# A change to a kernel

A Trainium2 kernel in raw Bass. Each change is traced through the code before it is run; then its result is given, and at the end why.

## The inputs

From the reference program:

~~~python
D_MODEL = 1024
BATCH = 1
SEQ = 256
DEPTH = 1
GRID_W = 64
CTX_LEN = 256
N_BRANCH = 3
D_BR = D_MODEL // 2
HY_ORDER = 2
HY_BANDS = 16
HY_POS_DIM = 1 + 2 * HY_BANDS
HY_FILTER_HID = 64
HY_DECAY_SLOW = 3.07
HY_DECAY_FAST = 15.35
FN_GROUPS = 4
FN_GROUP_W = D_BR // FN_GROUPS
ML_HEADS = 4
ML_HD = D_BR // ML_HEADS
ML_CHUNK = 128
ML_FGATE_LO = 3.0
ML_FGATE_HI = 6.0
P_HY = 3 * D_BR
P_FN = D_BR
P_ML = 4 * D_BR
P_MLG = 4 * ML_HEADS
P_GATE = N_BRANCH * D_MODEL
OFF_FN = P_HY
OFF_ML = OFF_FN + P_FN
OFF_MLG = OFF_ML + P_ML
OFF_GATE = OFF_MLG + P_MLG
P_TOT = OFF_GATE + P_GATE
MOE_GROUPS = 4
MOE_PER_GROUP = 4
MOE_EXPERTS = MOE_GROUPS * MOE_PER_GROUP
MOE_TOPK = 2
EXPERT_HID = D_MODEL // 4
EPS = 1e-6
DEPTH_2 = 2
HEAD_DIM = 64
D_MIX = D_MODEL
A_HEADS = (3 * D_MIX) // (8 * HEAD_DIM)
A_WIDTH = A_HEADS * HEAD_DIM
IDX_HEADS = 4
IDX_DIM = HEAD_DIM
DSA_TOPK_MAX = 256
B_HEADS = D_MIX // (4 * HEAD_DIM)
B_QK_DIM = HEAD_DIM // 2
B_WIDTH = B_HEADS * HEAD_DIM
def setup_inputs(seed=0):
    out = dict(first_inputs(seed))
    for name, value in second_inputs(seed + 1).items():
        if name != "x":
            out[name + "_2"] = value
    return out
def setup_inputs(seed=0):
    import zlib
    import numpy as np
    out = dict(_drawn_inputs(seed))
    spreads = {}
    factors = {'norm1_w': 3.059,
     'norm2_w': 5.322,
     'hy_f_freq': 3.845,
     'ml_conv_b': 8.0,
     'ml_norm_w': 5.69,
     'moe_rg_b': 8.0,
     'moe_re_b': 8.0,
     'diff_lambda_2': 3.7,
     'diff_subln_2': 8.0,
     'g_attn_2': 6.464,
     'g_ffn_2': 5.451,
     'g_final_2': 5.578}
    for name, (base, spread) in spreads.items():
        noise = np.random.default_rng([zlib.crc32(name.encode()), seed]).standard_normal(out[name].shape)
        drawn = base * np.exp(spread * noise) if base else spread * noise
        out[name] = __import__('jax').numpy.asarray(drawn.astype(out[name].dtype))
    for name, factor in factors.items():
        out[name] = (out[name] * factor).astype(out[name].dtype)
    return out
~~~

## The kernel

This version passes the check below. Parts that the changes do not touch are left out, as marked.

~~~python
import math
from contextlib import ExitStack
import concourse.bass as bass
import numpy as np
from concourse import mybir
F32 = mybir.dt.float32
I32 = mybir.dt.int32
ALU = mybir.AluOpType
ACT = mybir.ActivationFunctionType
AX = mybir.AxisListType
P = 128
T = 256
# ... lines 13 to 158 left out
CAP, NB = 96, 3
# ... lines 160 to 240 left out
def build(nc, A, blob_in, out):
    with ExitStack() as ctx:
# ... lines 243 to 245 left out
        def sem(name):
            if name not in sems:
                sems[name] = ctx.enter_context(nc.semaphore(name))
            return sems[name]
# ... lines 250 to 278 left out
        flags = sb("flags", [P, 2], I32)
        rt = sb("rt", [P, NT, 96])
# ... lines 281 to 285 left out
        ang = rt[:, :, :].rearrange("p b n -> p (b n)")[:, 0:96].rearrange("p (a b n) -> p a b n", a=4, b=NT)
        lamj = rt[:, 1, 0:32]
# ... lines 288 to 294 left out
        ps = ctx.enter_context(nc.psum_tensor("ps", [P, 8, 512], F32))
# ... lines 296 to 348 left out
        rows_of = {name: nc.dram_tensor(f"rows_{name}", ((MOE_JOBS[name] - 1) * CAP, D), F32).ap() for name in MOE_JOBS}
# ... lines 350 to 449 left out
        def _(pool):
# ... lines 451 to 473 left out
            for i, name in enumerate(("moe1", "moe2")):
                pool.wait_ge(sem("flag"), i + 1)
                over = pool.value_load(flags[P - 1:P, i:i + 1], min_val=0, max_val=1)
# ... lines 477 to 489 left out
        def _(pe):
# ... lines 491 to 911 left out
            def moe_mm(name, i):
                steps, jobs, (gu, dn) = moe_steps(name), MOE_JOBS[name], PLAN[name]
                final = len(MOE_WIDTHS[name]) - 1
                sel, selT, ye = region(R_SE, NT, CAP), region(R_ST, T)[0:CAP], region(R_YE, D)[0:CAP]
                he, actT, actT8 = region(R_HE, 2, KD, CAP), region(R_MT, 2, 4, T), region(R_MT, 8, T)
# ... lines 917 to 923 left out
                pe.wait_ge(sem("flag"), i + 1)
                over = pe.value_load(flags[P - 1:P, i:i + 1], min_val=0, max_val=1)
# ... lines 926 to 947 left out
                def gather(j, x0):
                    pe.wait_ge(sem(f"{name}_sel"), j + 1)
                    for k in range(KD):
                        for b in range(NT):
                            last = mm(ps[:, x0 + k // 4, (k % 4) * CAP:(k % 4 + 1) * CAP], xn2[:, b, k * P:(k + 1) * P], sel[:, b, :],
                               start=b == 0, stop=b == NT - 1)
                    if j == jobs - 1:
                        for b in range(NT):
                            last = nc.tensor.transpose(ps[0:CAP, x0 + 2, b * P:(b + 1) * P], sel[:, b, :], ident)
                    if name == "moe1" and j == 0:
                        pe.wait_ge(sem("weighted"), 1)
# ... lines 959 to 998 left out
                def large_weights():
                    pe.wait_ge(sem("weighted"), i + 1)
# ... lines 1001 to 1005 left out
                    last.then_inc(sem(f"{name}_sel"), 1)
                    pe.wait_ge(sem(f"{name}_sel"), 3)
# ... lines 1008 to 1159 left out
        def _(act):
# ... lines 1161 to 1329 left out
            def moe_silu(name, i):
                act.wait_ge(sem("flag"), i + 1)
                over = act.value_load(flags[P - 1:P, i:i + 1], min_val=0, max_val=1)
# ... lines 1333 to 1335 left out
                he, sg, ye = region(R_HE, 2, KD, CAP), region(R_MG, 8, T), region(R_YE, D)
                def he_in(j, x0):
                    act.wait_ge(sem(f"{name}_gathered"), j + 1)
                    for k in range(KD // 2, KD):
                        last = ac(he[:, j % 2, k, :], ps[:, x0 + k // 4, (k % 4) * CAP:(k % 4 + 1) * CAP], ACT.Identity,
                                  bias=mod[:, 24 + k:25 + k], scale=ga[:, 8 + k:9 + k])
                    last.then_inc(sem(f"{name}_he"), 1)
                def small():
                    he_in(0, 3)
                    for s in range(len(steps) + 1):
# ... lines 1346 to 1355 left out
                        if s and steps[s - 1][1] == final:
# ... lines 1357 to 1364 left out
                            if j < jobs - 1:
                                act.wait_ge(sem(f"{name}_ye"), 2 * (j + 1))
                                act.dma_start(rows_of[name][j * CAP:(j + 1) * CAP, :], ye[0:CAP, :]).then_inc(sem(f"{name}_stored"), 16)
# ... lines 1368 to 1405 left out
            for b in range(NT):
                ac(rt[:, b, 24:28], rt[:, b, 0:4], ACT.Exp, bias=rt[:, b, 28:29], accum_out=rt[:, b, 29:30])
            ac(rt[:, :, 31:32], rt[:, :, 30:31], ACT.Exp).then_inc(sem("rt_exp"), 1)
# ... lines 1409 to 1463 left out
            ac(rt[:, :, 31:32], rt[:, :, 30:31], ACT.Exp).then_inc(sem("rt_exp"), 1)
# ... lines 1465 to 1467 left out
        def _(dve):
# ... lines 1469 to 1648 left out
            v.tensor_scalar(z[:, ZQ:ZQ + 4, :], z[:, ZQ:ZQ + 4, :], float(P) ** -0.5, None, ALU.mult).then_inc(sem("ml_ready"), 1)
# ... lines 1650 to 1863 left out
            def both(a, n):
                return rt[:, :, a:a + n]
            def first_of(dst, val, m, n):
                v.tensor_tensor(both(64, n), both(val, n), bc(both(m, 1), P, NT, n), ALU.is_equal)
                fence()
                for b in range(NT):
                    v.tensor_tensor_scan(rt[:, b, 72:72 + n], rt[:, b, 64:64 + n], const("zero")[:, 0:n], 0.0, ALU.add, ALU.add)
                fence()
                v.scalar_tensor_tensor(both(dst, n), both(72, n), 1.0, both(64, n), ALU.is_equal, ALU.mult)
                fence()
            def top2(val, n):
                v.tensor_reduce(both(32, 1), both(val, n), AX.X, ALU.max)
                fence()
                first_of(48, val, 32, n)
                v.scalar_tensor_tensor(both(80, n), both(48, n), TAKEN, both(val, n), ALU.mult, ALU.add)
                fence()
                v.tensor_reduce(both(33, 1), both(80, n), AX.X, ALU.max)
                fence()
                first_of(56, 80, 33, n)
            def top2_weights(n, scale, dst):
                v.tensor_scalar(both(34, 1), both(31, 1), 1.0, None, ALU.add)
                fence()
                v.reciprocal(both(35, 1), both(34, 1))
                fence()
                if scale:
                    v.tensor_tensor(both(35, 1), both(35, 1), both(scale, 1), ALU.mult)
                    fence()
                v.tensor_tensor(both(36, 1), both(35, 1), both(31, 1), ALU.mult)
                v.tensor_tensor(both(64, n), both(48, n), bc(both(35, 1), P, NT, n), ALU.mult)
                fence()
                for b in range(NT):
                    v.scalar_tensor_tensor(dst[:, b], rt[:, b, 56:56 + n], rt[:, b, 36:37], rt[:, b, 64:64 + n], ALU.mult, ALU.add)
                fence()
            def router1():
                dve.wait_ge(sem("router_mm"), 2)
                v.tensor_tensor(both(0, 20), ps[:, 3, T:T + 64].rearrange("p (b n) -> p b n", b=NT)[:, :, 0:20],
                                bc(rb1[:, :].unsqueeze(1), P, NT, 20), ALU.add)
                fence()
                v.tensor_reduce(both(38, 1), both(0, 4), AX.X, ALU.max)
                fence()
                v.tensor_scalar(both(28, 1), both(38, 1), -1.0, None, ALU.mult)
                first_of(40, 0, 38, 4)
                v.tensor_copy(msk[:, :, 0:G1], both(40, 4)).then_inc(sem("masks"), 1)
                for b in range(NT):
                    v.tensor_tensor(rt[:, b, 64:80].rearrange("p (g e) -> p g e", g=4), rt[:, b, 4:20].rearrange("p (g e) -> p g e", g=4),
                                    bc(rt[:, b, 40:44].unsqueeze(2), P, 4, 4), ALU.mult)
                fence()
                for b in range(NT):
                    v.tensor_reduce(rt[:, b, 44:48], rt[:, b, 64:80].rearrange("p (g e) -> p e g", g=4), AX.X, ALU.add)
                fence()
                top2(44, 4)
                v.tensor_tensor(both(30, 1), both(33, 1), both(32, 1), ALU.subtract).then_inc(sem("rt_max"), 1)
            def weights1():
                dve.wait_ge(sem("rt_exp"), 1)
                v.reciprocal(both(39, 1), both(29, 1))
                fence()
                top2_weights(4, 39, both(88, 4))
                for b in range(NT):
                    last = v.tensor_tensor(comb[:, b, 0:16].rearrange("p (g e) -> p g e", g=4), bc(rt[:, b, 88:92].unsqueeze(1), P, 4, 4),
                                           bc(rt[:, b, 40:44].unsqueeze(2), P, 4, 4), ALU.mult)
                last.then_inc(sem("weighted"), 1)
            def router2():
                dve.wait_ge(sem("router_mm"), 4)
                v.tensor_copy(both(0, E2), ps[:, 3, T:T + 64].rearrange("p (b n) -> p b n", b=NT)[:, :, 0:E2])
                fence()
                top2(0, E2)
                v.tensor_tensor(msk[:, :, :], both(48, E2), both(56, E2), ALU.add).then_inc(sem("masks"), 1)
                v.tensor_tensor(both(30, 1), both(33, 1), both(32, 1), ALU.subtract).then_inc(sem("rt_max"), 1)
            def weights2():
                dve.wait_ge(sem("rt_exp"), 2)
                top2_weights(E2, None, comb[:, :, 0:E2])
                v.memset(dn[:, 12:13], 0.0).then_inc(sem("weighted"), 1)
            ya = region(R_YA, NT, D)
            def chunk_act(n, cols=T):
                for hb in range(2):
                    dve.wait_ge(sem("gate_silu"), n - 1 + hb)
                    v.tensor_tensor(region(R_AT, 2, T)[:, hb, 0:cols], region(R_SG, 2, T)[:, hb, 0:cols],
                                    ps[:, hb, cols:2 * cols], ALU.mult).then_inc(sem("act_ready"), 1)
            def moe_act(name, i, between):
                steps, jobs, down_ = moe_steps(name), MOE_JOBS[name], PLAN[name][1]
                final = len(MOE_WIDTHS[name]) - 1
                iota = region(R_IOTA, P)
                v.tensor_tensor_scan(iota, const("ones"), const("ones"), 0.0, ALU.mult, ALU.add)
                dve.wait_ge(sem("counted"), i + 1)
                count = ps[:, 3, 128:160].rearrange("p (b n) -> p b n", b=NT)[:, :, 0:jobs]
# ... lines 1949 to 1955 stand in the diff
                he, sg, act_ = region(R_HE, 2, KD, CAP), region(R_MG, 8, T), region(R_MA, 8, T)
                actT, actT8 = region(R_MT, 2, 4, T), region(R_MT, 8, T)
                per_e = 4 if name == "moe1" else 1
                w_, w_all = region(R_MW, 2, NB * per_e), region(R_MW + 24, 8, per_e * jobs)
                def select(j):
                    for b in range(NT):
                        last = v.tensor_scalar(sel[:, b, :], iota[:, 0:CAP], slots[:, b, j:j + 1], None, ALU.is_equal)
                    last.then_inc(sem(f"{name}_sel"), 1)
                select(0)
                (weights1, weights2)[i]()
                dve.wait_ge(sem("flag"), i + 1)
                over = dve.value_load(flags[P - 1:P, i:i + 1], min_val=0, max_val=1)
                def he_in(j, x0):
                    dve.wait_ge(sem(f"{name}_gathered"), j + 1)
                    for k in range(KD // 2):
                        v.tensor_scalar(he[:, j % 2, k, :], ps[:, x0 + k // 4, (k % 4) * CAP:(k % 4 + 1) * CAP],
                                        ga[:, 8 + k:9 + k], mod[:, 24 + k:25 + k], ALU.mult, ALU.add)
                    if name == "moe1":
                        v.tensor_copy(w_[:, j % 2, :], ps[:, x0 + 2, T:T + NB * per_e])
                    if j == jobs - 1:
                        v.tensor_copy(selT, ps[0:CAP, x0 + 2, 0:T])
                    fence()
                    v.memset(dn[:, 4:5], 0.0).then_inc(sem(f"{name}_he"), 1)
                    if j + 1 < jobs:
                        select(j + 1)
                    fence()
                def index():
                    if name == "moe1":
                        hot = [msk[:, :, 0:jobs]]
                    else:
                        hot = [rt[:, :, 48:48 + jobs], rt[:, :, 56:56 + jobs]]
                    v.tensor_scalar(w_all[:, 0, 0:jobs], iota[:, 0:jobs], float(CAP), -float(CAP) - 1.0, ALU.mult, ALU.add)
                    fence()
                    v.tensor_tensor(pos[:, :, 0:jobs - 1], slots[:, :, 0:jobs - 1],
                                    bc(w_all[:, 0, 0:jobs - 1].unsqueeze(1), P, NT, jobs - 1), ALU.add)
                    fence()
                    for t_, h in enumerate(hot):
                        for b in range(NT):
                            v.tensor_tensor_reduce(w_all[:, 1, 0:jobs - 1], h[:, b, 0:jobs - 1], pos[:, b, 0:jobs - 1], 1.0, 0.0,
                                                   ALU.mult, ALU.add, rowx[:, 2 * t_ + b:2 * t_ + b + 1])
                            v.tensor_scalar(roww[:, 2 * t_ + b:2 * t_ + b + 1], h[:, b, jobs - 1:jobs], -1.0, 1.0, ALU.mult, ALU.add)
                            fence()
                            if name == "moe2":
                                v.tensor_tensor(roww[:, 2 * t_ + b:2 * t_ + b + 1], roww[:, 2 * t_ + b:2 * t_ + b + 1],
                                                rt[:, b, 35 + t_:36 + t_], ALU.mult)
                    n = NT * len(hot)
                    v.tensor_copy(rowi[:, 0:n], rowx[:, 0:n]).then_inc(sem(f"{name}_index"), 1)
                    fence()
                def small():
                    he_in(0, 3)
                    index()
                    for s in range(len(steps) + 1):
                        a0, x0 = 3 * (s % 2), 3 * ((s + 1) % 2)
                        if s < len(steps):
                            job, c, width = steps[s]
                            n = width // 4
                            if c == final and job + 1 < jobs:
                                he_in(job + 1, x0)
                            for t_ in range(NB):
                                dve.wait_ge(sem(f"{name}_silu"), NB * s + t_ + 1)
                                if name == "moe2":
                                    last = v.tensor_tensor(act_[:, t_, 0:n], sg[:, t_, 0:n], ps[:, a0 + t_, n:2 * n], ALU.mult)
                                for e in range(per_e if name == "moe1" else 0):
                                    h = slice(e * n // per_e, (e + 1) * n // per_e)
                                    i_ = per_e * t_ + e
                                    last = v.scalar_tensor_tensor(act_[:, t_, h], sg[:, t_, h], w_[:, job % 2, i_:i_ + 1],
                                                                  ps[:, a0 + t_, n + h.start:n + h.stop], ALU.mult, ALU.mult)
                                last.then_inc(sem(f"{name}_act"), 1)
                                fence()
                                v.transpose(actT[:, s % 2, t_, 0:n], act_[:, t_, 0:n]).then_inc(sem(f"{name}_actT"), 1)
                        if s and steps[s - 1][1] == final:
                            dve.wait_ge(used, down_[s - 1][-1][3])
                            if steps[s - 1][0]:
                                dve.wait_ge(sem(f"{name}_stored"), 16 * steps[s - 1][0])
                            for t_, q in ((t_, q) for t_ in range(NB) for q in (0, 1)):
                                last = v.tensor_copy(ye[32 * t_:32 * t_ + 32, q * 256:(q + 1) * 256],
                                                     ps[32 * q:32 * q + 32, 6 + t_ // 2, (t_ % 2) * 256:(t_ % 2 + 1) * 256])
                            last.then_inc(sem(f"{name}_ye"), 1)
                        if name == "moe2" and s == len(steps) - 2:
                            rows_in()
                    if name == "moe1":
                        dve.wait_ge(sem(f"{name}_rows"), 16 * NT * picked[name])
                    for b in range(NT):
                        dve.wait_ge(sem(f"{name}_spread"), 2 * b + 2)
                        rest = all_ps[:, b * D:(b + 1) * D]
                        if name == "moe1":
                            v.scalar_tensor_tensor(xn2[:, b, :], ya[:, b, :], roww[:, b:b + 1], rest, ALU.mult, ALU.add)
                            fence()
                            last = add_gated(b, 0, D, xn2[:, b, :], 1)
                        else:
                            v.scalar_tensor_tensor(xn2[:, b, :], rest, comb[:, b, jobs - 1:jobs], grow[:, 1, :], ALU.mult, ALU.mult)
                            fence()
                            last = v.tensor_tensor(x[:, b, :], x[:, b, :], xn2[:, b, :], ALU.add)
                        last.then_inc(sem("block_in"), 1)
                        between(b)
                def rows_in():
                    dve.wait_ge(sem(f"{name}_rows"), 16 * NT * picked[name])
                    for b in range(NT):
                        v.tensor_scalar(ya[:, b, :], ya[:, b, :], roww[:, b:b + 1], None, ALU.mult)
                    fence()
                    for b in range(NT):
                        v.scalar_tensor_tensor(ya[:, b, :], yb[:, b, :], roww[:, 2 + b:3 + b], ya[:, b, :], ALU.mult, ALU.add)
                    fence()
                    for b in range(NT):
                        add_gated(b, 0, D, ya[:, b, :], 1)
                    fence()
                def large_act(n, j, s):
                    dve.wait_ge(sem(f"{name}_silu"), n + 1)
                    w = steps[s][2] // 4
                    for t_ in range(8):
                        for e in range(per_e):
                            h = slice(e * w // per_e, (e + 1) * w // per_e)
                            last = v.scalar_tensor_tensor(act_[:, t_, h], sg[:, t_, h], w_all[:, t_, bass.ds(j * per_e + e, 1)],
                                                          ps[:, t_, w + h.start:w + h.stop], ALU.mult, ALU.mult)
                    last.then_inc(sem(f"{name}_act"), 1)
                    fence()
                def large_turn(s):
                    w = steps[s][2] // 4
                    v.transpose(actT8[:, :, 0:w], act_[:, :, 0:w]).then_inc(sem(f"{name}_actT"), 1)
                    fence()
                def large_add(n):
                    fence()
                    dve.wait_ge(sem(f"{name}_ye"), n + 1)
                    v.tensor_tensor(ya, ya, xn2, ALU.add)
                def large():
                    v.memset(ya, 0.0)
                    dve.wait_ge(sem(f"{name}_sel"), 1)
                    v.tensor_copy(w_all, ps[:, 0, 0:8 * per_e * jobs].rearrange("p (t n) -> p t n", t=8)).then_inc(sem(f"{name}_sel"), 1)
                    fence()
                    large_act(0, 0, 0)
                    large_turn(0)
                    n = len(MOE_WIDTHS[name])
                    with dve.Fori(0, jobs - 1) as j:
                        for s in range(1, n + 1):
                            large_act(j * n + s, j + s // n, s)
                            large_add(j * n + s - 1)
                            large_turn(s)
                    r = (jobs - 1) * n
                    for s in range(1, n):
                        large_act(r + s, jobs - 1, s)
                        large_add(r + s - 1)
                        large_turn(r + s)
                    large_add(r + n - 1)
                    fence()
                    for b in range(NT):
                        add_gated(b, 0, D, ya[:, b, :], 1).then_inc(sem("block_in"), 1)
                        between(b)
                with dve.If(over > 0):
                    large()
                with dve.Else():
                    small()
                fence()
            def first_scaled(b):
                fence()
                v.tensor_tensor(xn2[:, b, :], x[:, b, :], late[:, 0:D], ALU.mult)
                dve.wait_ge(sem("row_std"), 3 + 2 * b)
                v.reciprocal(st[:, 4 + b:5 + b], st[:, 2 + b:3 + b]).then_inc(sem("row_scaled"), 1)
                fence()
            def last_scaled(b):
                fence()
                v.tensor_tensor(xn2[:, b, :], x[:, b, :], late[:, D:2 * D], ALU.mult)
                if b:
                    last_rows(0)
            def last_rows(b):
                dve.wait_ge(sem("row_std"), 13 + b)
                v.reciprocal(st[:, 4 + b:5 + b], st[:, 2 + b:3 + b])
                fence()
                v.tensor_scalar(xn2[:, b, :], xn2[:, b, :], st[:, 4 + b:5 + b], None, ALU.mult).then_inc(sem("y_final"), 1)
            out_add("out1", 1, 1)
            norm_columns(3, hT, ga[:, 8:16], mod[:, 24:32])
            router1()
            dve.wait_ge(sem("late_in"), 32)
            moe_act("moe1", 0, first_scaled)
            ada_first(1, "ga0")
            ada_rest(1, "gf0")
            for b in range(NT):
                v.tensor_scalar(x[:, b, :], xn2[:, b, :], st[:, 4 + b:5 + b], None, ALU.mult)
                dve.wait_ge(sem("row_std"), 4 + 2 * b)
                fence()
                v.reciprocal(st[:, 12 + b:13 + b], st[:, 10 + b:11 + b])
                fence()
                v.tensor_scalar(xn2[:, b, :], x[:, b, :], st[:, 12 + b:13 + b], None, ALU.mult).then_inc(sem("normed"), 1)
            for l in range(2):
                norm_columns(4 + 2 * l, hT, ga, mod, 4 - 4 * l)
                gate_rows(l + 1)
                pj = region(R_PJ, NT, D_IN)
                spans = ((O_QA, A_H + 1, HD, 8, 0), (O_QI, 5, HD, 8, 0), (O_QB, 16, 32, 4, 8), (O_QC, 2 * C_H, HD, 8, 0))
                at = [R_SM + b * 1024 for b in range(NT)]
                for off, heads, w, half, f in spans:
                    end = off + heads * w
                    dve.wait_ge(sem("pj_in"), 6 * l + next(j for j, (c, n) in enumerate(IN2_COLS) if c + n >= end) + 1)
                    n, parts = heads * half, []
                    for b in range(NT):
                        heads_ = pj[:, b, off:end].rearrange("p (h n) -> p h n", n=w)
                        x1, x2 = heads_[:, :, 0:half], heads_[:, :, half:2 * half]
                        c_, s_ = (bc(t[:, b, f:f + half].unsqueeze(1), P, heads, half) for t in (cosn, sinn))
                        t_ = [region(at[b] + i * n, heads, half) for i in range(4)]
                        at[b] += 4 * n
                        for t, a_, w_ in zip(t_, (x1, x2, x2, x1), (c_, s_, c_, s_)):
                            v.tensor_tensor(t, a_, w_, ALU.mult)
                        parts.append((x1, x2, t_))
                    fence()
                    for x1, x2, t_ in parts:
                        v.tensor_tensor(x1, t_[0], t_[1], ALU.subtract)
                        last = v.tensor_tensor(x2, t_[2], t_[3], ALU.add)
                dve.wait_ge(sem("pj_in"), 6 * (l + 1))
                for b in range(NT):
                    last = v.tensor_scalar(wix[:, b, :], pj[:, b, O_WI:O_WI + 4], 0.5 * 0.125, None, ALU.mult)
                last.then_inc(sem("roped"), 1)
                fence()
# ... lines 2166 to 2175 left out
                tops = (top[:, :], rt[:, 0, 0:8])
# ... lines 2177 to 2195 left out
                for qb in range(NT):
                    v.tensor_scalar(sc[qb][1], sc[qb][0], TAKEN / 1.5, MASKED, ALU.is_gt, ALU.mult)
# ... lines 2198 to 2203 left out
                def mask_scores(j):
# ... lines 2205 to 2209 left out
                    scale = float(32 if br == "B" else HD) ** -0.5
# ... lines 2211 to 2328 left out
~~~

## The check

Each version is built for the chip and then run in the instruction-level simulator with its race detector on. The run must end, and the outputs must be finite and agree with the reference within bounds. A version can fail by a data race, a semaphore race, a deadlock, NaN or inf, wrong values, a read of memory that it has not written, or a refusal by the build. The simulator fills memory that was never written with NaN and refuses most reads of bytes that still belong to an earlier tile.

## Change 1, to the kernel above

~~~diff
--- before.py
+++ after.py
@@ -1949,7 +1949,7 @@
                 v.tensor_reduce(rt[:, 0, 64:65], count[:, NT - 1, :], AX.X, ALU.max)
                 v.tensor_tensor(slots[:, :, 0:jobs], count, msk[:, :, 0:jobs], ALU.mult)
                 fence()
-                v.tensor_scalar(flags[:, i:i + 1], rt[:, 0, 64:65], float(CAP), None, ALU.is_gt).then_inc(sem("flag"), 1)
+                v.tensor_scalar(flags[:, i:i + 1], rt[:, 0, 64:65], float(10), None, ALU.is_gt).then_inc(sem("flag"), 1)
                 sel, selT, ye = region(R_SE, NT, CAP), region(R_ST, T)[0:CAP], region(R_YE, D)
                 yb = region(R_YB, NT, D)
                 pos, rowx, roww = region(R_ROW, NT, E2), region(R_ROW + 16, 4), region(R_ROW + 20, 4)
~~~

### Trace

1. The diff has one hunk with one line. In `moe_act`, the immediate compared with `rt[:, 0, 64:65]` falls from `float(CAP)` = 96 to 10. The result goes to `flags[:, i:i + 1]`, with the same `.then_inc(sem("flag"), 1)`. No shape, buffer, bank or increment changes. `CAP`, the `sel` widths and `rows_of` stay as they were.

2. Legality: the instruction keeps its operands. Only an fp32 immediate differs, which the Trainium skill describes as the normal form of a Vector scalar constant. This closes.

3. Which way does the branch go? The flag is read at partition 127 by `value_load(flags[P - 1:P, i:i + 1], ...)` after `wait_ge(sem("flag"), i + 1)`, on Pool, PE, ACT and DVE alike. The line above the changed one takes the maximum of `count[:, NT - 1, :]` over the jobs. The matmul that forms `count` is left out; its use as slot numbers in `slots = count * msk` shows a running count, so the last token's row holds the totals. For moe1, `msk` is the first-of-max over 4 groups, so 256 tokens fall into 4 jobs. One job then has at least 256/4 = 64 tokens, and 64 > 10 whatever the draw. The flag for i = 0 is therefore 1, and every engine that reads it sees the same 1, so the engines agree on the branch.

4. Consequence: `with dve.If(over > 0): large()` now always runs for moe1. With 96 it ran only when a job overflowed its 96 slots. Nothing printed shows that the passing run ever entered it, so `large()` has to be traced on its own.

5. Count `moe1_sel` by hand, from 0. On DVE, `select(0)` stands before the branch and ends with `last.then_inc(sem(f"{name}_sel"), 1)`: value 1. DVE then runs `weights1`, which raises `weighted` to 1, and enters `large()`. On PE, `large_weights` starts with `pe.wait_ge(sem("weighted"), i + 1)`, writes, and does `last.then_inc(sem(f"{name}_sel"), 1)`: value 2. The DVE copy out of PSUM adds one: value 3. PE then has `pe.wait_ge(sem(f"{name}_sel"), 3)`. The three printed increments fit that 3 exactly.

6. Does the DVE wait cover the PE result? `large()` does `v.memset(ya, 0.0)`, `dve.wait_ge(sem(f"{name}_sel"), 1)`, then `v.tensor_copy(w_all, ps[:, 0, 0:8 * per_e * jobs]...)`. For moe1 this reads 8 * 4 * 4 = 128 columns of bank 0. The wait asks for 1, and `select(0)` on the same engine already gave 1. PE's increment is the second, so the wait passes without it.

7. Could another DVE wait order the read? After `select(0)` come `rt_exp` (from ACT, for the exponential), `flag` (DVE's own increment) and the value load. `weighted` goes from DVE to PE, the wrong direction for this. No printed wait after `weighted` names a PE result of `large_weights`. The five lines that issue the PE writes are left out, but the increment on `last` followed by PE's wait for 3, and the copy into `w_all` from bank 0, mark that output as what DVE reads. The suspicion stands: a PE write and a DVE read of bank 0 are unordered. The Trainium skill's PSUM page says that a TensorE write and a VectorE read on one bank and quadrant at once raise a collision, and that PSUM needs semaphore guards by bank.

8. Is it a semaphore race instead? PE's increment follows `weighted`, which DVE raises after `select(0)`, so the first unit always comes from `select(0)`. The wait is met by one known increment, merely the wrong one. The conflict is on the memory.

9. Deadlock? PE's 3 is reached by select, PE and the copy, so this handshake moves on. In the loop, `large_act(j * n + s, ...)` waits `silu` at j*n+s+1: for n steps per job the first trip asks from 2 up, a middle trip j = 1 from n+2, and the tail continues at r = (jobs-1)*n. The sequence has no gap. `large_add` asks `ye` for n+1 in the same sequence. The producers' lines are left out.

10. Values: the copy may take old bank 0 contents as expert weights, giving finite wrong sums, but that follows from the same missing order. moe2 runs the same `large()` whenever its flag is set.

11. Weighing: the branch change is certain for moe1, and the unordered bank 0 read in `large()` is met on every run that takes the branch, before any output. Wrong values would only come after it. The forecast is a data race between PE's weight writes in `large_weights` and DVE's `tensor_copy(w_all, ps[:, 0, ...])`.

Verdict before the run: it fails with a data race (chance of passing: 10 in 100).

### Result

The version failed with a data race.

~~~text
PsumBankConflict: PSUM bank conflict (core 0): PE WRITE(ps) and the earlier DVE READ(ps) both use PSUM bank 0, partitions 0-31, and nothing orders them: the earlier instruction is DVE instruction #550 and engine PE is only synchronized with DVE instructions through #548.
Prior Instruction I-23047 : DVE TensorCopy wait:S[moe1_sel]>=1 out=[dt.float32@arena_set+12120:[[15376, 128], [1, 128]]] in=[dt.float32@ps_set:[[4096, 128], [1, 128]]]  update:S[moe1_sel]++1
Current Instruction I-4246 :  PE Matmult wait:S[weighted]>=1 out=[dt.float32@ps_set:[[4096, 32], [1, 16]]] in=[dt.float32@comb_set:[[40, 128], [1, 16]], dt.float32@blob_set:[[5807, 128], [1, 32]]] start_tensor_calc=True stop_tensor_calc=True tile_size=(128, 32) tile_position=(0, 0) 
~~~

## Trying a fix

Step 6 found it: the prior TensorCopy, DVE #550, waits for moe1_sel>=1, which select(0) alone meets. The current PE Matmult waits for weighted>=1 and knows DVE only through #548. The copy must count PE's increment, hence 2; moe2 shares the line.

~~~diff
--- before.py
+++ after.py
@@ -2080,5 +2080,5 @@
                 def large():
                     v.memset(ya, 0.0)
-                    dve.wait_ge(sem(f"{name}_sel"), 1)
+                    dve.wait_ge(sem(f"{name}_sel"), 2)
                     v.tensor_copy(w_all, ps[:, 0, 0:8 * per_e * jobs].rearrange("p (t n) -> p t n", t=8)).then_inc(sem(f"{name}_sel"), 1)
                     fence()
~~~

With 2, the copy waits for select(0) and for the increment on PE's last write; PE needs only weighted, already raised, so no cycle arises. The copy's own increment still makes 3 for PE's next wait. The remaining risk is the rest of large(): its loop and its producers on PE and ACT are largely unprinted, and a second fault there would now show. Chance of passing: 84 in 100.

The patched version passed the check.

The run confirms the wait of 2 with the limit still at 10, though the patched version was not run on a chip. The patch cures the fault and gives up only an overlap that the data forbids. That PE's increment sits on its last write was a guess at left-out lines, though the printed `last.then_inc` supports it. Whether `moe2` took `large()` in this run is not shown.

## Why change 1 failed

The rule that decides is semaphore ordering in the code: a wait orders only the increments that its count cannot be reached without. At 2, `select(0)` cannot meet the wait alone, and the copy's own unit comes after the wait. The Trainium skill states that matmuls complete in program order.

Before the change, the limit of 96 very likely kept `moe1` in `small()`, though the largest count is not printed. A chip could be harmed: stale weights by the code's order, or the bank collision that step 7 describes.

The trace in hindsight. The forecast was right, by the real cause. Steps 5 and 6 decided it, and they hold.

Steps 5 to 7 rested on the left-out lines of `large_weights`. The message settles that doubt: it shows a PE matmul into bank 0 that waits for `weighted`. Step 3 rested on the left-out matmul that forms `count`; the DVE copy in the message shows that `large()` ran. Step 9's doubt about the left-out producers of `silu` and `ye` is settled for `moe1` by the patched version, which passed with the limit still at 10.

To carry over. When a changed threshold sends execution into another branch, trace that branch's semaphore counts from the value held on entry. A wait meant for another engine's increment must ask for a count that cannot be reached before that increment, and the waiting engine's own increments count too.
